# A change to a kernel

A Trainium2 kernel in Tile. Each change is traced through the code before it is run; then its result is given, and at the end why.

## The inputs

From the reference program:

~~~python
D_MODEL = 1024
BATCH = 1
SEQ = 1024
DEPTH = 1
ATT_HEADS = 8
ATT_KV_HEADS = 2
ATT_HEAD_DIM = 64
ATT_GROUP = ATT_HEADS // ATT_KV_HEADS
WINDOW = 128
ATT_BLOCK = 128
RET_HEADS = 4
RET_KEY_DIM = 128
RET_VAL_DIM = 256
RET_CHUNK = 128
D_FF = -(-8 * D_MODEL // (3 * 256)) * 256
EPS = 1e-6
ATT_Q_W = ATT_HEADS * ATT_HEAD_DIM
ATT_KV_W = ATT_KV_HEADS * ATT_HEAD_DIM
RET_QK_W = RET_HEADS * RET_KEY_DIM
RET_V_W = RET_HEADS * RET_VAL_DIM
IN_WIDTHS = (ATT_Q_W, ATT_KV_W, ATT_KV_W, RET_QK_W, RET_QK_W, RET_V_W, RET_V_W, D_MODEL, D_MODEL)
D_IN = sum(IN_WIDTHS)
HEAD_DIM = 64
D_MIX = D_MODEL
D_ATTN = D_MIX // 2
D_SGU = D_MIX - D_ATTN
N_ATTN_HEADS = D_ATTN // HEAD_DIM
N_SGU_GROUPS = D_SGU // HEAD_DIM
SGU_GROUP_DIM = D_SGU // N_SGU_GROUPS
D_IN_PROJ = 3 * D_ATTN + 2 * D_SGU
DILATED_BRANCHES = ((128, 1), (512, 4), (2048, 16))
SGU_CHUNK = 128
D_FF_2 = 4 * D_MODEL
N_REL_BUCKETS = 32
REL_MAX_DISTANCE = 1024
RMS_EPS = 1e-6
LN_EPS = 1e-5
NEG_INF = -1e30
def setup_inputs(seed=0):
    out = dict(first_inputs(seed))
    for name, value in second_inputs(seed + 1).items():
        if name != "x":
            out[name + "_2"] = value
    return out
def setup_inputs(seed=0):
    import zlib
    import numpy as np
    out = dict(_drawn_inputs(seed))
    spreads = {}
    factors = {'norm_mix': 2.763,
     'att_sinks': 28.688,
     'ret_gn_gain': 6.773,
     'norm_ffn': 3.451,
     'sgu_ln_b_2': 5.431}
    for name, (base, spread) in spreads.items():
        noise = np.random.default_rng([zlib.crc32(name.encode()), seed]).standard_normal(out[name].shape)
        drawn = base * np.exp(spread * noise) if base else spread * noise
        out[name] = __import__('jax').numpy.asarray(drawn.astype(out[name].dtype))
    for name, factor in factors.items():
        out[name] = (out[name] * factor).astype(out[name].dtype)
    return out
~~~

## The kernel

This version passes the check below. Parts that the changes do not touch are left out, as marked.

~~~python
from collections import deque
from contextlib import ExitStack
import numpy as np
import concourse.bass as bass
import concourse.tile as tile
from concourse import mybir
from concourse._compat import with_exitstack
F32 = mybir.dt.float32
F32R = mybir.dt.float32r
I32 = mybir.dt.int32
AF = mybir.ActivationFunctionType
ALU = mybir.AluOpType
PSUM = bass.MemoryType.PSUM
DRAM = bass.MemoryType.DRAM
P = 128
D = 1024
SEQ = 1024
NT = SEQ // P
DFF = 2816
DFF2 = 4096
EPS = 1e-6
LN_EPS = 1e-5
BIG = 3.0e38
O_AQ, O_AK, O_AV, O_RQ, O_RK, O_RV, O_RG, O_GA, O_GR = 0, 512, 640, 768, 1280, 1792, 2816, 3840, 4864
RET_LOG_G = np.log(1.0 - np.exp2(-5.0 - np.arange(4, dtype=np.float64)))
L_CLS = 512
L_BAND = 384
L_BIAS = L_CLS + L_BAND
# ... lines 29 to 48 left out
    def bucket(rel):
        n = np.abs(rel)
        nf = np.maximum(n, 1).astype(np.float32)
        large = 8 + (np.log(nf / np.float32(8)) / np.float32(np.log(128.0)) * np.float32(8)).astype(np.int32)
        large = np.minimum(large, 15)
        return np.where(rel > 0, 16, 0) + np.where(n < 8, n, large)
# ... lines 55 to 65 left out
            onehot[bucket(np.array(dl)), L_CLS + kk] = 1.0
            row[L_CLS + kk] = 0.0
    c["c_onehot"] = onehot
    c["c_row"] = row
    return c
class Act:
    def __init__(self, k, name, nkt):
        self.k, self.name, self.nkt = k, name, nkt
        self.t = {}
    def pair(self, kp, half):
        if (kp, half) not in self.t:
            self.t[(kp, half)] = (
                self.k.S(f"{self.name}h{kp}_{half}", [P, 2, 512], F32R),
                self.k.S(f"{self.name}l{kp}_{half}", [P, 2, 512], F32R),
            )
        return self.t[(kp, half)]
    def half(self, kt, half):
        h, l = self.t[(kt // 2, half)]
        return h[:, kt % 2, :], l[:, kt % 2, :]
    def tok(self, kt, t):
        h, l = self.t[(kt // 2, t // 4)]
        o = (t % 4) * P
        return h[:, kt % 2, o : o + P], l[:, kt % 2, o : o + P]
class Kern:
    NS = 44
    def __init__(self, ctx, tc, a):
        self.tc, self.nc, self.a = tc, tc.nc, a
        self.cp = ctx.enter_context(tc.tile_pool(name="cp", bufs=1))
        self.sp = ctx.enter_context(tc.tile_pool(name="sp", bufs=self.NS))
        self.rp = ctx.enter_context(tc.tile_pool(name="rp", bufs=2))
        self.hp = ctx.enter_context(tc.tile_pool(name="hp", bufs=5))
        self.mp = ctx.enter_context(tc.tile_pool(name="mp", bufs=24))
        self.pm = ctx.enter_context(tc.tile_pool(name="pm", bufs=5, space=PSUM))
        self.pt = ctx.enter_context(tc.tile_pool(name="pt", bufs=2, space=PSUM))
        self.pv = ctx.enter_context(tc.tile_pool(name="pv", bufs=1, space=PSUM))
        self.dp = ctx.enter_context(tc.tile_pool(name="dp", bufs=1, space=DRAM))
        self.n = 0
        self.pend, self.act = deque(), []
        self.chunks, self.pieces = [], []
        self.raw, self.raw_next, self.raw_live = {}, 0, 0
        self.n_split, self.n_used = 0, 0
        self.ready = {}
        self.ahead = 1
    def nm(self, s):
        self.n += 1
        return f"{s}_{self.n}"
    def S(self, name, shape=(P, 1024), dt=F32):
        return self.sp.tile(list(shape), dt, tag="s", name=self.nm(name))
    def H(self, name, shape=(P, 512), dt=F32):
        return self.hp.tile(list(shape), dt, tag="h", name=self.nm(name))
    def M(self, name, n):
        return self.mp.tile([P, 8], F32, tag="m", name=self.nm(name))[:, :n]
    def PM(self, name):
        return self.pm.tile([P, 512], F32, tag="mm", name=self.nm(name))
    def PS(self, name):
        return self.PM(name)
    def PT(self, name):
        return self.pt.tile([P, 4, P], F32, tag="tp", name=self.nm(name))
    def PV(self, name):
        return self.pv.tile([P, 512], F32, tag="pv", name=self.nm(name))
    def pump(self, new=1):
        for g in list(self.act):
            try:
                next(g)
            except StopIteration:
                self.act.remove(g)
        for _ in range(new):
            if not self.pend:
                break
            g = self.pend.popleft()
            try:
                next(g)
                self.act.append(g)
            except StopIteration:
                pass
    def drain(self, new=1):
        while self.pend or self.act:
            self.pump(new)
    def add_chunk(self, loads):
        self.chunks.append({"loads": loads, "left": 0})
        return len(self.chunks) - 1
    def add_piece(self, key, ck, shape, src):
        self.chunks[ck]["left"] += 1
        self.pieces.append((key, ck, shape, src))
    def load_raw(self, upto):
        while self.raw_next < len(self.chunks) and self.raw_next <= upto and self.raw_live < 2:
            ck = self.raw_next
            r = self.rp.tile([P, 2048], F32, tag="raw", name=self.nm("raw"))
            for dst, src in self.chunks[ck]["loads"]:
                self.nc.sync.dma_start(dst(r), src)
            self.raw[ck] = r
            self.raw_next += 1
            self.raw_live += 1
# ... lines 159 to 174 left out
    def tick(self):
        if self.n_split < len(self.pieces) and self.n_split - self.n_used < self.ahead:
            self.split_next()
    def get(self, key):
        while key not in self.ready:
            self.split_next()
        self.n_used += 1
        return self.ready.pop(key)
    def w_cols(self, w, kt0, nkt, c0, ncol):
        v = w[kt0 * P : (kt0 + nkt) * P, c0 : c0 + ncol].rearrange("(k p) c -> p k c", p=P)
        return (lambda r: r[:, : nkt * ncol].rearrange("p (k c) -> p k c", k=nkt)), v
    def t_chunk(self, w, c0, keys, kt0=0, nkt=8):
        ncol = P * len(keys)
        ck = self.add_chunk([self.w_cols(w, kt0, nkt, c0, ncol)])
        for u, key in enumerate(keys):
            def src(hi, lo, r, u=u):
                return hi, lo, r[:, : nkt * ncol].rearrange("p (k c) -> p k c", k=nkt)[:, :, u * P : (u + 1) * P]
            self.add_piece(key, ck, [P, nkt, P], src)
    def t2_chunk(self, wa, ca, wb, cb, keys):
        def load(s):
            return lambda r: r.rearrange("p (k s c) -> p k s c", k=8, s=2)[:, :, s, :]
        va = wa[:, ca : ca + P].rearrange("(k p) c -> p k c", p=P)
        vb = wb[:, cb : cb + P].rearrange("(k p) c -> p k c", p=P)
        ck = self.add_chunk([(load(0), va), (load(1), vb)])
        for u, key in enumerate(keys):
            def src(hi, lo, r, u=u):
                return hi, lo, r.rearrange("p (k s c) -> p k s c", k=8, s=2)[:, :, u, :]
            self.add_piece(key, ck, [P, 8, P], src)
    def m_chunk(self, w, kt0, nkt, c0, ncol, keys):
        ck = self.add_chunk([self.w_cols(w, kt0, nkt, c0, ncol)])
        n = nkt // len(keys)
        for u, key in enumerate(keys):
            def src(hi, lo, r, u=u):
                return hi, lo, r[:, : nkt * ncol].rearrange("p (k c) -> p k c", k=nkt)[:, u * n : (u + 1) * n, :]
            self.add_piece(key, ck, [P, n, ncol], src)
    def t_group(self, ps, w, X, half, kts, wk0=0, cs=0):
        nc = self.nc
        hi, lo = w
        n = len(kts)
        for i, kt in enumerate(kts):
            xh, xl = X.half(kt, half)
            wh, wl = hi[:, i + wk0, cs : cs + P], lo[:, i + wk0, cs : cs + P]
            nc.tensor.matmul(ps, wh, xh, start=(i == 0), stop=False)
            nc.tensor.matmul(ps, wh, xl, start=False, stop=False)
            nc.tensor.matmul(ps, wl, xh, start=False, stop=(i == n - 1))
    def t_unit(self, w, X, evac, kts=range(8)):
        for half in range(2):
            ps = self.PM("mm")
            self.t_group(ps, w, X, half, kts)
            self.tick()
            evac(half, ps)
            self.pump()
    def m_group(self, ps, X, t, ws):
        nc = self.nc
        n = len(ws)
        for i, (kt, wh, wl) in enumerate(ws):
            xh, xl = X.tok(kt, t)
            nc.tensor.matmul(ps, xh, wh, start=(i == 0), stop=False)
            nc.tensor.matmul(ps, xh, wl, start=False, stop=False)
            nc.tensor.matmul(ps, xl, wh, start=False, stop=(i == n - 1))
    def rstd(self, ssq, n, scale, eps):
        nc = self.nc
        v, s, r, u, w = (self.M(x, n) for x in ("rv", "rs", "rr", "ru", "rw"))
        ec = self.eps_col[eps]
        if n == 1:
            nc.scalar.activation(s, ssq, AF.Sqrt, bias=ec, scale=scale)
            nc.scalar.activation(v, ssq, AF.Identity, bias=ec, scale=scale)
            nc.vector.reciprocal(r, s)
            nc.scalar.activation(u, r, AF.Square)
            nc.scalar.activation(u, u, AF.Copy, scale=v)
            nc.scalar.activation(u, u, AF.Identity, bias=self.eps_col[1.5], scale=-0.5)
            nc.scalar.activation(w, u, AF.Copy, scale=r)
            return w
        nc.vector.tensor_scalar(v, ssq, scale, eps, op0=ALU.mult, op1=ALU.add)
        nc.scalar.activation(s, v, AF.Sqrt)
        nc.vector.reciprocal(r, s)
        nc.vector.tensor_tensor(u, r, r, ALU.mult)
        nc.vector.tensor_tensor(u, u, v, ALU.mult)
        nc.vector.tensor_scalar(u, u, -0.5, 1.5, op0=ALU.mult, op1=ALU.add)
        nc.vector.tensor_tensor(w, r, u, ALU.mult)
        return w
    def to_feat(self, xn, X, t):
        nc = self.nc
        o = (t % 4) * P
        for q in range(2):
            tp = self.PT("tp")
            for s in range(4):
                kt = 4 * q + s
                nc.tensor.transpose(tp[:, s, :], xn[:, kt * P : (kt + 1) * P], self.ident)
            for e in range(2):
                h, l = X.pair(2 * q + e, t // 4)
                nc.scalar.copy(h[:, :, o : o + P], tp[:, 2 * e : 2 * e + 2, :])
                nc.vector.tensor_tensor(
                    l[:, :, o : o + P], tp[:, 2 * e : 2 * e + 2, :], h[:, :, o : o + P].bitcast(F32), ALU.subtract)
    def norm_chain(self, xt, t, g_bc, X):
        nc = self.nc
        xn = self.S("xn")
        ssq = self.M("ssq", 1)
        nc.scalar.activation(xn, xt, AF.Square, accum_out=ssq)
        r = self.rstd(ssq, 1, 1.0 / D, EPS)
        nc.vector.scalar_tensor_tensor(xn, xt, r, g_bc, op0=ALU.mult, op1=ALU.mult)
        yield
        self.to_feat(xn, X, t)
    def bcast(self, name, ap, n=1024):
        t = self.S(name, [P, n])
        self.nc.sync.dma_start(t, ap.partition_broadcast(P))
        return t
    def plan(self):
        a = self.a
# ... lines 284 to 288 left out
            def load(s):
                return lambda r: r.rearrange("p (k s c) -> p k s c", k=8, s=2)[:, :, s, :]
            ck = self.add_chunk([(load(0), va), (load(1), vb)])
            for j in range(2):
                def src(hi, lo, r, j=j):
                    f = lambda t: t.rearrange("p k (s c) -> p k s c", s=2)
                    return f(hi), f(lo), r.rearrange("p (k s c) -> p k s c", k=8, s=2)[:, :, :, 64 * j : 64 * j + 64]
# ... lines 296 to 302 left out
        def ga_piece(i):
            if i // 2 not in ga_ck:
                ga_ck[i // 2] = self.add_chunk([self.w_cols(w_in, 0, 8, O_GA + 256 * (i // 2), 256)])
            def src(hi, lo, r, u=i % 2):
                return hi, lo, r.rearrange("p (k c) -> p k c", k=8)[:, :, u * P : (u + 1) * P]
            self.add_piece(f"ga{i}", ga_ck[i // 2], [P, 8, P], src)
        ao_ck = {}
        def ao_piece(i):
            c = i // 2
            if c not in ao_ck:
                loads = []
                for s in range(2):
                    v = wao[256 * s : 256 * s + 256, 512 * c : 512 * c + 512].rearrange("(k p) c -> p k c", p=64)
                    loads.append((lambda r, s=s: r[64 * s : 64 * s + 64].rearrange("p (k c) -> p k c", k=4), v))
                ao_ck[c] = self.add_chunk(loads)
            def src(hi, lo, r, u=i % 2):
                return hi, lo, r.rearrange("p (k c) -> p k c", k=4)[:, :, u * 256 : u * 256 + 256]
            self.add_piece(f"ao{i}", ao_ck[c], [P, 4, 256], src)
# ... lines 321 to 328 left out
        for half in range(2):
# ... lines 330 to 332 left out
                    def src(hi, lo, r, u=u):
                        return hi, lo, r.rearrange("p (k c) -> p k c", k=4)[:, :, u * 256 : u * 256 + 256]
                    self.add_piece(f"ro{half}_{2 * c + u}", ck, [P, 4, 256], src)
        def m_full(w, c0, key):
            for c in range(2):
                self.m_chunk(w, 4 * c, 4, c0, 512, [f"{key}_{2 * c}", f"{key}_{2 * c + 1}"])
# ... lines 339 to 360 left out
    def run(self):
        nc, a = self.nc, self.a
        self.plan()
        dp = self.dp
        self.ident = self.cp.tile([P, P], F32, name="ident")
        nc.sync.dma_start(self.ident, a["c_main"][:, 0:P])
        self.eps_col = {}
        for val in (EPS, LN_EPS, 1.5):
            self.eps_col[val] = self.cp.tile([P, 1], F32, name=self.nm("ec"))
            nc.vector.memset(self.eps_col[val], val)
        X = Act(self, "X", 8)
        xin = a["x"][0]
        g_mix = None
        for t in range(NT):
            xt = self.S("xt")
            nc.sync.dma_start(xt, xin[t * P : (t + 1) * P, :])
            if t == 0:
                g_mix = self.bcast("gmix", a["norm_mix"][0])
            self.pend.append(self.norm_chain(xt, t, g_mix, X))
            if t == 3:
                self.load_raw(10 ** 9)
            self.pump()
        dec = self.S("dec")
        nc.sync.dma_start(dec, a["c_main"][:, P : 9 * P])
        self.dect = [dec[:, P * h : P * (1 + h)] for h in range(4)]
        self.dq = [dec[:, P * (4 + h) : P * (5 + h)] for h in range(4)]
        self.dk = self.cp.tile([P, 4], F32, name="dk")
        nc.sync.dma_start(self.dk, a["c_main"][:, 9 * P :])
        self.drain()
        self.block1(X)
    def block1(self, X):
# ... lines 392 to 396 left out
        sink = self.cp.tile([P, 8], F32, name="sink")
        nc.sync.dma_start(sink, a["att_sinks"][0].partition_broadcast(P))
        nsink = self.cp.tile([P, 8], F32, name="nsink")
        nc.vector.tensor_scalar(nsink, sink, -1.0, None, op0=ALU.mult)
        self.sink, self.nsink = sink, nsink
        gnr = self.cp.tile([16, P], F32, name="gnr")
        nc.sync.dma_start(gnr[0:8, :], a["ret_gn_gain"][0].rearrange("(r c) -> r c", c=P))
        nc.sync.dma_start(gnr[8:16, :], a["sgu_b_2"][0])
        gcol = self.cp.tile([P, 16], F32, name="gcol")
# ... lines 406 to 414 left out
        def av_evac(h, ps):
            nc.scalar.copy(avt[:, 512 * h : 512 * h + 512], ps)
        def av_tr():
            for h in range(2):
                tp = self.PT("tp")
                for s in range(4):
                    t = 4 * h + s
                    nc.tensor.transpose(tp[:, s, :], avt[:, t * P : t * P + P], self.ident)
                nc.vector.tensor_copy(av[:, 512 * h : 512 * h + 512], tp.rearrange("p a b -> p (a b)"))
                yield
        self.t_unit(self.get("av"), X, av_evac)
        self.pend.append(av_tr())
        aq = []
        for t in range(4):
            q = self.S(f"aq{t}")
            aq.append(q)
            self.t_unit(self.get(f"aq{t}"), X, lambda h, ps: nc.vector.tensor_copy(q[:, 512 * h : 512 * h + 512], ps))
        self.drain()
        att = Act(self, "att", 4)
        for n in range(NT):
            for u in range(2):
                self.pend.append(self.att1_quad(n, u, aq, ak, av, att))
        gr_d = [dp.tile([P, 1024], F32, name=f"gr_d{i}") for i in range(8)]
        rg_d = [dp.tile([P, 1024], F32, name=f"rg_d{i}") for i in range(8)]
        for i in range(8):
            st = self.S("grs")
            self.t_unit(self.get(f"gr{i}"), X, lambda h, ps: nc.scalar.activation(
                st[:, 512 * h : 512 * h + 512], ps, AF.Tanh, scale=0.5))
            nc.sync.dma_start(gr_d[i], st)
        for i in range(8):
            st = self.S("rgs")
            def ev(h, ps):
                sl = st[:, 512 * h : 512 * h + 512]
                nc.scalar.activation(sl, ps, AF.Tanh, scale=0.5)
                nc.vector.scalar_tensor_tensor(sl, sl, 1.0, ps, op0=ALU.add, op1=ALU.mult)
            self.t_unit(self.get(f"rg{i}"), X, ev)
            nc.sync.dma_start(rg_d[i], st)
        self.drain()
        m_d = [dp.tile([P, 1024], F32, name=f"m_d{i}") for i in range(8)]
        ao = None
        for i in range(8):
            wga = self.get(f"ga{i}")
            if i % 2 == 0:
                ao = self.get(f"ao{i // 2}")
            st = self.S("m1")
            for half in range(2):
                pg = self.PM("ga")
                self.t_group(pg, wga, X, half, range(8))
                self.tick()
                tg = self.H("tg")
                nc.scalar.activation(tg, pg, AF.Tanh, scale=0.5)
                po = self.PM("ao")
                self.t_group(po, ao, att, half, range(4), cs=P * (i % 2))
                self.tick()
                nc.vector.scalar_tensor_tensor(st[:, 512 * half : 512 * half + 512], tg, 1.0, po, op0=ALU.add, op1=ALU.mult)
            nc.sync.dma_start(m_d[i], st)
        self.ret = Act(self, "ret", 8)
        for h in range(4):
            qd, kT = self.S("qd"), self.S("kT")
            v = [self.S("rv") for _ in range(2)]
            def q_ev(half, ps):
                nc.vector.tensor_tensor(
                    qd[:, 512 * half : 512 * half + 512].rearrange("p (c i) -> p c i", i=P),
                    ps.rearrange("p (c i) -> p c i", i=P),
                    self.dq[h][:, None, :].to_broadcast([P, 4, P]), ALU.mult)
# ... lines 480 to 483 left out
            for tt in range(4):
# ... lines 485 to 488 left out
                nc.scalar.copy(v[tt // 2][:, 512 * (tt % 2) : 512 * (tt % 2) + 512], ps)
                self.pump()
            self.drain()
            self.queue_retention(h, qd, kT, v, rg_d)
        MG = Act(self, "mg", 8)
        part = []
        for rnd in range(2):
            ro = None
            for i in range(8):
# ... lines 498 to 506 left out
                for half in range(2):
# ... lines 508 to 511 left out
                    g = self.H("g")
                    nc.vector.scalar_tensor_tensor(g, tr[:, sl], 1.0, ps, op0=ALU.add, op1=ALU.mult)
                    if rnd == 0:
                        nc.vector.tensor_tensor(m[:, sl], m[:, sl], g, ALU.add)
                    else:
                        nc.vector.tensor_tensor(g, m[:, sl], g, ALU.add)
                        hi, lo = MG.pair(i // 2, half)
                        nc.scalar.copy(hi[:, i % 2, :], g)
                        nc.vector.tensor_tensor(lo[:, i % 2, :], g, hi[:, i % 2, :].bitcast(F32), ALU.subtract)
                    self.pump()
            if rnd == 0:
                self.drain()
        res = []
        xin = a["x"][0]
        g_ffn = self.bcast("gffn", a["norm_ffn"][0])
        X2 = Act(self, "h1", 8)
        for ch in range(2):
            ws = [self.get(f"wo{ch}_{s}") for s in range(4)]
            wl = [(kt, ws[kt // 2][0][:, kt % 2, :], ws[kt // 2][1][:, kt % 2, :]) for kt in range(8)]
            for t in range(NT):
                if ch == 0:
                    xt = self.S("xt")
                    nc.sync.dma_start(xt, xin[t * P : (t + 1) * P, :])
                    res.append(xt)
                ps = self.PM("wo")
                self.m_group(ps, MG, t, wl)
                if ch == 0 or t >= 6:
                    self.tick()
                sl = res[t][:, 512 * ch : 512 * ch + 512]
                nc.vector.scalar_tensor_tensor(sl, ps, 0.5, sl, op0=ALU.mult, op1=ALU.add)
                if ch == 1:
                    self.pend.append(self.norm_chain(res[t], t, g_ffn, X2))
                self.pump()
        self.ffn1(X2, res)
    def ffn1(self, X, res):
        nc, a, dp = self.nc, self.a, self.dp
        x2_d = [dp.tile([P, 1024], F32, name=f"x2_d{t}") for t in range(NT)]
        Z = Act(self, "h2", 8)
        gf, gm = None, None
        self.ahead = 2
        for ci, (k0, n) in enumerate(self.ffn_chunks):
            last = ci == len(self.ffn_chunks) - 1
            mid = Act(self, "mid", n)
            for i in range(n):
                wg, wu = self.get(f"g{k0 + i}"), self.get(f"u{k0 + i}")
                for half in range(2):
                    if half == 1 and ci == 0 and i == 0:
                        self.drain()
                    pg = self.PM("g")
                    self.t_group(pg, wg, X, half, range(8))
                    self.tick()
                    sg = self.H("sg")
                    nc.scalar.activation(sg, pg, AF.Silu)
                    self.pump()
                    pu = self.PM("u")
                    self.t_group(pu, wu, X, half, range(8))
                    self.tick()
# ... lines 569 to 572 left out
                    nc.vector.tensor_tensor(lo[:, i % 2, :], f, hi[:, i % 2, :].bitcast(F32), ALU.subtract)
                    self.pump()
            if ci == 2:
                self.bias_build()
            if last:
                gf = self.bcast("gf", a["final_norm"])
                gm = self.bcast("gm", a["g_pre_mix_2"][0])
            for ch in range(2):
                ws = [self.get(f"d{k0}_{ch}_{s}") for s in range(n // 2)]
                wl = [(kt, ws[kt // 2][0][:, kt % 2, :], ws[kt // 2][1][:, kt % 2, :]) for kt in range(n)]
                for t in range(NT):
                    ps = self.PM("d")
                    self.m_group(ps, mid, t, wl)
                    self.tick()
                    sl = res[t][:, 512 * ch : 512 * ch + 512]
                    nc.vector.tensor_tensor(sl, ps, sl, ALU.add)
                    if last and ch == 1:
                        self.pend.append(self.final_chain(res[t], t, gf, gm, x2_d[t], Z))
                    self.pump()
        self.block2(Z, x2_d)
    def final_chain(self, xt, t, gf, gm, x2_d, Z):
        nc = self.nc
        xn = self.S("xn")
        ssq = self.M("ssq", 1)
        nc.scalar.activation(xn, xt, AF.Square, accum_out=ssq)
        r = self.rstd(ssq, 1, 1.0 / D, EPS)
        nc.vector.scalar_tensor_tensor(xt, xt, r, gf, op0=ALU.mult, op1=ALU.mult)
        nc.sync.dma_start(x2_d, xt)
        yield
        ssq = self.M("ssq", 1)
        nc.scalar.activation(xn, xt, AF.Square, accum_out=ssq)
        r = self.rstd(ssq, 1, 1.0 / D, EPS)
        nc.vector.scalar_tensor_tensor(xn, xt, r, gm, op0=ALU.mult, op1=ALU.mult)
        yield
        self.to_feat(xn, Z, t)
    def att1_quad(self, n, u, aq, ak, av, att):
        nc = self.nc
        nk = P if n == 0 else 2 * P
        nh = nk // P
        k0 = max(0, (n - 1) * P)
        c0 = 2 * P - nk
        sc = [self.PS("sc") for _ in range(2)]
        for j in range(2):
            for s in range(2):
                pr = slice(64 * s, 64 * s + 64)
                nc.tensor.matmul(sc[s][:, 256 * j : 256 * j + nk], aq[2 * u + j][pr, n * P : n * P + P],
                                 ak[pr, k0 : k0 + nk], start=True, stop=True)
        z = self.S("z", [P, 4, 256])
        nm, den, es = self.M("nm", 4), self.M("den", 4), self.M("es", 4)
        for s in range(2):
            for j in range(2):
                h, x = 4 * s + 2 * u + j, 2 * s + j
                nc.vector.tensor_tensor_reduce(
                    out=z[:, x, :nk], in0=sc[s][:, 256 * j : 256 * j + nk], in1=self.alibi[h][:, c0:], scale=-0.125,
                    scalar=self.nsink[:, h : h + 1], op0=ALU.add, op1=ALU.min, accum_out=nm[:, x : x + 1])
                nc.scalar.activation(z[:, x, :nk], z[:, x, :nk], AF.Exp, bias=nm[:, x : x + 1], scale=-1.0,
                                     accum_out=den[:, x : x + 1])
        sk = self.sink.rearrange("p (s r) -> p s r", s=2)[:, :, 2 * u : 2 * u + 2]
        nc.vector.tensor_tensor(es.rearrange("p (s r) -> p s r", s=2), nm.rearrange("p (s r) -> p s r", s=2), sk, ALU.add)
        nc.scalar.activation(es, es, AF.Exp)
        nc.vector.tensor_tensor(den, den, es, ALU.add)
        nc.vector.reciprocal(den, den)
        yield
        pT = self.S("pT", [P, 8, P])
        for s in range(2):
# ... lines 638 to 642 left out
            if s == 0:
                nc.scalar.copy(dst, tp[:, : 2 * nh, :])
            else:
                nc.vector.tensor_copy(dst, tp[:, : 2 * nh, :])
        yield
        pv = self.PV("pv")
        for s in range(2):
# ... lines 650 to 656 left out
        nc.vector.tensor_tensor(
            at.rearrange("p j s d -> p s j d"), pv[:, 0:256].rearrange("p (s j d) -> p s j d", s=2, j=2),
            den.rearrange("p (s j) -> p s j", s=2)[:, :, :, None].to_broadcast([P, 2, 2, 64]), ALU.mult)
        yield
        tp = self.PT("tp")
        for j in range(2):
# ... lines 663 to 667 left out
    def queue_retention(self, h, qd, kT, v, rg_d):
        nc = self.nc
        gc = float(np.exp(RET_LOG_G[h] * 128.0))
        st = {"S": None, "o": [None, None], "mv": None}
        g_dec = self.dect[h]
        def chunk(c):
            cs = slice(c * P, c * P + P)
            vc = v[c // 4][:, 256 * (c % 4) : 256 * (c % 4) + 256]
            tp = self.PT("tp")
            nc.tensor.matmul(tp[:, 0, :], kT[:, cs], qd[:, cs], start=True, stop=True)
            if c < 7:
                nc.tensor.transpose(tp[:, 1, :], kT[:, cs], self.ident)
            sd = self.H("sd", [P, 2, P])
            nc.vector.tensor_tensor(sd[:, 0, :], tp[:, 0, :], g_dec, ALU.mult)
            if c < 7:
                nc.vector.tensor_scalar(sd[:, 1, :], tp[:, 1, :], self.dk[:, h : h + 1], None, op0=ALU.mult)
            yield
            if c % 4 == 0:
                st["o"][c // 4] = self.S("ro", [P, 4, 256])
            if c == 0:
                st["mv"] = self.mp.tile([P, 8, 2], F32, tag="mv", name=self.nm("mv"), bufs=4)
            po = self.PS("po")[:, 0:256]
            nc.tensor.matmul(po, sd[:, 0, :], vc, start=True, stop=(c == 0))
            if c > 0:
                nc.tensor.matmul(po, qd[:, cs], st["S"], start=False, stop=True)
            if c < 7:
                kv = self.PV("kv")[:, 0:256]
                nc.tensor.matmul(kv, sd[:, 1, :], vc, start=True, stop=True)
                new = self.hp.tile([P, 256], F32, tag="st", name=self.nm("st"), bufs=2)
                if c == 0:
                    nc.vector.tensor_copy(new, kv)
                else:
                    nc.vector.scalar_tensor_tensor(new, st["S"], gc, kv, op0=ALU.mult, op1=ALU.add)
                st["S"] = new
            o = st["o"][c // 4][:, c % 4, :]
            nc.scalar.copy(o, po)
            bs = self.M("bs", 6)
            nc.vector.bn_stats(bs, o)
            nc.vector.bn_aggr(st["mv"][:, c, :], bs)
        def finish():
            r = self.rstd(st["mv"][:, :, 1], 8, 1.0, EPS)
            sg = [self.S("sgr") for _ in range(2)]
            for f in range(2):
                nc.sync.dma_start(sg[f], rg_d[2 * h + f])
            for c in range(8):
                o = st["o"][c // 4][:, c % 4, :]
                nc.vector.tensor_scalar(o, o, st["mv"][:, c, 0:1], r[:, c : c + 1], op0=ALU.subtract, op1=ALU.mult)
                if c % 4 == 3:
                    yield
            for half in range(2):
                for f in range(2):
                    tp = self.PT("tp")
                    for s in range(4):
                        nc.tensor.transpose(tp[:, s, :], st["o"][half][:, s, f * P : f * P + P], self.ident)
                    raw = self.H("rr")
                    nc.vector.scalar_tensor_tensor(
                        raw, tp.rearrange("p a b -> p (a b)"), self.gn2[:, 2 * h + f : 2 * h + f + 1],
                        sg[f][:, 512 * half : 512 * half + 512], op0=ALU.mult, op1=ALU.mult)
                    hi, lo = self.ret.pair(h, half)
                    nc.scalar.copy(hi[:, f, :], raw)
                    nc.vector.tensor_tensor(lo[:, f, :], raw, hi[:, f, :].bitcast(F32), ALU.subtract)
                    yield
        for c in range(8):
            self.pend.append(chunk(c))
        self.pend.append(finish())
    def bias_build(self):
        nc, a, dp = self.nc, self.a, self.dp
        rb = self.cp.tile([32, 8], F32, name="rb")
# ... lines 736 to 740 left out
        R = self.S("R", [8, L_BIAS])
        for lo, hi in ((0, L_CLS), (L_CLS, L_BIAS)):
            ps = self.PS("bias")
            nc.tensor.matmul(ps[0:8, : hi - lo], rb, oh[:, lo:hi], start=True, stop=True)
            nc.vector.scalar_tensor_tensor(R[:, lo:hi], ps[0:8, : hi - lo], 8.0, rw[:, lo:hi], op0=ALU.mult, op1=ALU.add)
        d1 = dp.tile([8, L_BIAS], F32, name="bias_d1")
        nc.sync.dma_start(d1, R)
        d2 = dp.tile([8, P, L_BIAS], F32, name="bias_d2")
        nc.sync.dma_start(d2, bass.AP(tensor=d1.tensor, offset=d1.offset, ap=[[L_BIAS, 8], [0, P], [1, L_BIAS]]))
        self.bias_d = d2
    def bias_load(self, off, n, name):
        d2 = self.bias_d
        per = 1024 // n
        tiles = []
        for h0 in range(0, 8, per):
            m = min(per, 8 - h0)
            t = self.S(name, [P, m, n])
            src = bass.AP(tensor=d2.tensor, offset=d2.offset + h0 * P * L_BIAS + off + 127,
                          ap=[[L_BIAS - 1, P], [P * L_BIAS, m], [1, n]])
            self.nc.sync.dma_start(t, src)
            tiles += [t[:, i, :] for i in range(m)]
        return tiles
    def block2(self, Z, x2_d):
        nc, a, dp = self.nc, self.a, self.dp
        self.ahead = 4
        v_d = dp.tile([SEQ, 512], F32, name="v_d")
        def pieces(key):
            ws = [self.get(f"{key}_{s}") for s in range(4)]
            return [(kt, ws[kt // 2][0][:, kt % 2, :], ws[kt // 2][1][:, kt % 2, :]) for kt in range(8)]
        wl = pieces("v")
        for t in range(NT):
            if t == 4:
                self.drain()
            ps = self.PM("v")
            self.m_group(ps, Z, t, wl)
            self.tick()
            vt = self.H("vt")
            nc.scalar.copy(vt, ps)
            nc.sync.dma_start(v_d[t * P : (t + 1) * P, :], vt)
            self.pump()
        zv = [self.S("zv", [P, 2, 512]) for _ in range(4)]
        zu = [self.S("zu", [P, 2, 512]) for _ in range(4)]
        mv = self.mp.tile([P, 8, 2], F32, tag="mv", name="lnmv", bufs=4)
        wl = pieces("zv")
        for t in range(NT):
            ps = self.PM("zv")
            self.m_group(ps, Z, t, wl)
# ... lines 788 to 791 left out
            nc.vector.bn_stats(bs, o)
            nc.vector.bn_aggr(mv[:, t, :], bs)
        wsr = self.S("wsr", [P, 8, P])
        nc.sync.dma_start(wsr, a["sgu_w_2"][0].rearrange("g t s -> t g s"))
# ... lines 796 to 799 left out
        wl = pieces("zu")
        for t in range(NT):
            ps = self.PM("zu")
            self.m_group(ps, Z, t, wl)
            self.tick()
            nc.scalar.activation(zu[t // 2][:, t % 2, :], ps, AF.Gelu_apprx_tanh)
        r = self.rstd(mv[:, :, 1], 8, 1.0, LN_EPS)
        wsT = self.S("wsT", [P, 8, P])
        for q in range(2):
# ... lines 809 to 812 left out
        MX = Act(self, "mx", 8)
        for t in range(NT):
            self.pend.append(self.sgu_tile(t, zv, zu, mv, r, lng, lnb, wsT, MX))
        qs, ks = [], []
        for i in range(4):
# ... lines 818 to 820 left out
        for i in range(4):
# ... lines 822 to 829 left out
            self.t_unit(self.get(f"k{i}"), Z, lambda h, ps: nc.scalar.copy(k[:, 512 * h : 512 * h + 512], ps))
        self.drain()
        cls_d = dp.tile([SEQ, 528], F32, name="cls_d")
        for c in range(4):
# ... lines 834 to 841 left out
        bb = self.bias_load(L_CLS, 256, "bb")
        self.drain()
        for n in range(NT):
            co = self.S("co", [P, 528])
            ca = self.S("ca", [P, 528])
            nc.sync.dma_start(ca, cls_d[n * P : n * P + P, :])
            for u in range(2):
                self.pend.append(self.dil_quad("b", n, u, qs, ks, vb, bb, co, None, ca, MX))
            self.pump()
            self.pump()
        self.drain()
        gpo = self.bcast("gpo", a["g_post_mix_2"][0])
        gpf = self.bcast("gpf", a["g_pre_ffn_2"][0])
        x3_d = [dp.tile([P, 1024], F32, name=f"x3_d{t}") for t in range(NT)]
        ys, xs = [], []
        sq = self.mp.tile([P, 8, 2], F32, tag="mv", name="msq", bufs=4)
        X3 = Act(self, "h3", 8)
        self.ahead = 2
        for ch in range(2):
            wl = pieces(f"wp{ch}")
            for t in range(NT):
                if ch == 0:
                    ys.append(self.S("y"))
                else:
                    xt = self.S("x2")
                    nc.sync.dma_start(xt, x2_d[t])
                    xs.append(xt)
# ... lines 869 to 875 left out
                nc.scalar.activation(junk, sl, AF.Square, accum_out=sq[:, t, ch : ch + 1])
                if ch == 1:
                    self.pend.append(self.post_chain(ys[t], xs[t], t, sq, gpo, gpf, x3_d[t], X3))
                self.pump()
        self.ffn2(X3, x3_d)
    def post_chain(self, y, xt, t, sq, gpo, gpf, x3_d, X3):
        nc = self.nc
        ssq = self.M("ssq", 1)
        nc.vector.tensor_tensor(ssq, sq[:, t, 0:1], sq[:, t, 1:2], ALU.add)
        r = self.rstd(ssq, 1, 1.0 / D, EPS)
        nc.vector.scalar_tensor_tensor(y, y, r, gpo, op0=ALU.mult, op1=ALU.mult)
        nc.vector.tensor_tensor(xt, xt, y, ALU.add)
        nc.sync.dma_start(x3_d, xt)
        yield
        ssq = self.M("ssq", 1)
        nc.scalar.activation(y, xt, AF.Square, accum_out=ssq)
        r = self.rstd(ssq, 1, 1.0 / D, EPS)
        nc.vector.scalar_tensor_tensor(y, xt, r, gpf, op0=ALU.mult, op1=ALU.mult)
        yield
        self.to_feat(y, X3, t)
    def ffn2(self, X, x3_d):
        nc, a = self.nc, self.a
        ys, xs = [], {}
        gpo = None
        self.ahead = 2
        for c in range(8):
            mid = Act(self, "mid2", 4)
            for i in range(4):
                w = self.get(f"f{4 * c + i}")
                for half in range(2):
                    if half == 1 and c == 0 and i == 0:
                        self.drain()
                    ps = self.PM("f")
                    self.t_group(ps, w, X, half, range(8))
                    self.tick()
                    rl = self.H("rl")
                    nc.scalar.activation(rl, ps, AF.Relu)
                    f = self.H("f")
                    nc.vector.tensor_tensor(f, rl, rl, ALU.mult)
                    hi, lo = mid.pair(i // 2, half)
                    nc.scalar.copy(hi[:, i % 2, :], f)
                    nc.vector.tensor_tensor(lo[:, i % 2, :], f, hi[:, i % 2, :].bitcast(F32), ALU.subtract)
                    self.pump()
            if c == 7:
                gpo = self.bcast("gpo2", a["g_post_ffn_2"][0])
            for ch in range(2):
                ws = [self.get(f"e{c}_{ch}_{s}") for s in range(2)]
                wl = [(kt, ws[kt // 2][0][:, kt % 2, :], ws[kt // 2][1][:, kt % 2, :]) for kt in range(4)]
                for t in range(NT):
                    if c == 0 and ch == 0:
                        ys.append(self.S("y2"))
                    if c == 7 and ch == 1:
                        xs[t] = self.S("x3")
                        nc.sync.dma_start(xs[t], x3_d[t])
# ... lines 930 to 933 left out
                    if c == 0:
                        nc.vector.tensor_copy(sl, ps)
                    else:
                        nc.vector.tensor_tensor(sl, ps, sl, ALU.add)
                    if c == 7 and ch == 1:
                        self.pend.append(self.out_chain(ys[t], xs[t], t, gpo))
                    self.pump()
        self.drain()
    def out_chain(self, y, xt, t, gpo):
        nc = self.nc
        junk = self.S("junk")
        ssq = self.M("ssq", 1)
        nc.scalar.activation(junk, y, AF.Square, accum_out=ssq)
        r = self.rstd(ssq, 1, 1.0 / D, EPS)
        nc.vector.scalar_tensor_tensor(y, y, r, gpo, op0=ALU.mult, op1=ALU.mult)
        nc.vector.tensor_tensor(y, y, xt, ALU.add)
        nc.sync.dma_start(self.a["out"][0][t * P : (t + 1) * P, :], y)
        yield
    def sgu_tile(self, t, zv, zu, mv, r, lng, lnb, wsT, MX):
        nc = self.nc
        z, g = zv[t // 2][:, t % 2, :], zu[t // 2][:, t % 2, :]
        nc.vector.tensor_scalar(z, z, mv[:, t, 0:1], r[:, t : t + 1], op0=ALU.subtract, op1=ALU.mult)
        nc.vector.tensor_tensor(z, z, lng, ALU.mult)
        nc.vector.tensor_tensor(z, z, lnb, ALU.add)
        yield
        ps = self.PS("sgu")
        for q in range(8):
            nc.tensor.matmul(ps[:, 64 * q : 64 * q + 64], wsT[:, q, :], z[:, 64 * q : 64 * q + 64], start=True, stop=True)
        m = self.H("mx", [P, 8, 64])
        nc.vector.tensor_tensor(m, ps.rearrange("p (g c) -> p g c", g=8),
                                self.sgub[:, :, None].to_broadcast([P, 8, 64]), ALU.add)
        m2 = m.rearrange("p g c -> p (g c)")
        nc.vector.tensor_tensor(m2, m2, g, ALU.mult)
        yield
        self.tr4(m2, MX, 2, t)
    def tr4(self, m2, MX, kp0, t):
        nc = self.nc
        tp = self.PT("tp")
        for s in range(4):
            nc.tensor.transpose(tp[:, s, :], m2[:, s * P : s * P + P], self.ident)
        o = (t % 4) * P
        for e in range(2):
            hi, lo = MX.pair(kp0 + e, t // 4)
            nc.scalar.copy(hi[:, :, o : o + P], tp[:, 2 * e : 2 * e + 2, :])
            nc.vector.tensor_tensor(
                lo[:, :, o : o + P], tp[:, 2 * e : 2 * e + 2, :], hi[:, :, o : o + P].bitcast(F32), ALU.subtract)
    def dil_quad(self, kind, where, u, qs, ks, vt, bias, co, cls_d, ca=None, MX=None):
        nc = self.nc
        if kind == "c":
            c, qb = where
            q0, k0, step, nk, b0 = c + 512 * qb, c, 4, 256, 128 - 128 * qb
            segs = [(0, P, vt[c][:, 0, :]), (P, P, vt[c][:, 1, :])]
        else:
            n = where
            lo, hi = max(0, P * n - 64), min(SEQ, P * n + 192)
# ... lines 989 to 994 left out
        for j in range(2):
            for s in range(2):
                pr = slice(64 * s, 64 * s + 64)
                nc.tensor.matmul(
                    sc[s][:, 256 * j : 256 * j + nk], qs[2 * u + j][pr, q0 : q0 + step * (P - 1) + 1 : step],
                    ks[2 * u + j][pr, k0 : k0 + step * (nk - 1) + 1 : step], start=True, stop=True)
        z = self.S("z", [P, 4, 256])
        for s in range(2):
            for j in range(2):
                h, x = 4 * u + 2 * j + s, 2 * j + s
                nmc = co[:, 520 + h : 521 + h]
                nc.vector.tensor_tensor_reduce(
                    out=z[:, x, :nk], in0=sc[s][:, 256 * j : 256 * j + nk], in1=bias[h][:, b0 : b0 + nk], scale=-0.125,
                    scalar=BIG, op0=ALU.add, op1=ALU.min, accum_out=nmc)
                nc.scalar.activation(z[:, x, :nk], z[:, x, :nk], AF.Exp, bias=nmc, scale=-1.0,
                                     accum_out=co[:, 512 + h : 513 + h])
        yield
        pT = self.S("pT", [P, 8, P])
        for g in range(2):
# ... lines 1014 to 1017 left out
            if kind == "c" or segs[0][1] == segs[1][1]:
                if g == 0:
                    nc.scalar.copy(pT[:, 0:4, :], tp)
                else:
                    nc.vector.tensor_copy(pT[:, 4:8, :], tp)
            else:
                for e, (o, w, _) in enumerate(segs):
                    src = tp.rearrange("p (x e) q -> p x e q", e=2)[0:w, :, e, :]
                    dst = pT[:, 4 * g : 4 * g + 4, :].rearrange("p (x e) q -> p x e q", e=2)[0:w, :, e, :]
                    if g == 0:
                        nc.scalar.copy(dst, src)
                    else:
                        nc.vector.tensor_copy(dst, src)
        yield
        pv = self.PV("pv")
        for x in range(4):
# ... lines 1034 to 1043 left out
        if u == 0:
            return
        yield
        t = where
        d = self.mp.tile([P, 2, 8], F32, tag="d2", name=self.nm("d2"), bufs=4)
        e = self.mp.tile([P, 2, 8], F32, tag="d2", name=self.nm("d2"), bufs=4)
# ... lines 1050 to 1055 left out
        nc.vector.tensor_tensor(d[:, 1, :], e[:, 1, :], co[:, 512:520], ALU.mult)
        nc.vector.tensor_tensor(rc, d[:, 0, :], d[:, 1, :], ALU.add)
        nc.vector.reciprocal(rc, rc)
        nc.vector.tensor_tensor(e, e, rc[:, None, :].to_broadcast([P, 2, 8]), ALU.mult)
        for s, src in enumerate((ca, co)):
            v3 = src[:, 0:512].rearrange("p (h d) -> p h d", h=8)
            nc.vector.tensor_tensor(v3, v3, e[:, s, :, None].to_broadcast([P, 8, 64]), ALU.mult)
        nc.vector.tensor_tensor(co[:, 0:512], co[:, 0:512], ca[:, 0:512], ALU.add)
        yield
        self.tr4(co[:, 0:512], MX, 0, t)
@with_exitstack
def kernel_body(ctx: ExitStack, tc: tile.TileContext, args: dict):
    with tc.manual_schedule():
        Kern(ctx, tc, args).run()
_INS = ['x', 'norm_mix', 'w_in', 'att_sinks', 'ret_gn_gain', 'w_att_o', 'w_ret_o', 'w_out', 'norm_ffn', 'w_gate',
        'w_up', 'w_down', 'final_norm', 'g_pre_mix_2', 'w_in_2', 'sgu_ln_g_2', 'sgu_ln_b_2', 'sgu_w_2', 'sgu_b_2',
        'w_out_2', 'g_post_mix_2', 'g_pre_ffn_2', 'w_ff1_2', 'w_ff2_2', 'g_post_ffn_2', 'rel_bias_2']
_OUT = (1, 1024, 1024)
def kernel(**inputs):
# ... lines 1075 to 1078 left out
    data = {name: np.ascontiguousarray(inputs[name]) for name in _INS}
    data.update(_constants())
    for name, arr in data.items():
        arrays[f"in_{name}_dram"] = arr
        args[name] = nc.dram_tensor(f"in_{name}_dram", arr.shape, mybir.dt.from_np(arr.dtype), kind="ExternalInput").ap()
    args["out"] = nc.dram_tensor("out_0_dram", _OUT, F32, kind="ExternalOutput").ap()
# ... lines 1085 to 1089 left out
~~~

## The check

Each version is built for the chip and then run in the instruction-level simulator with its race detector on. The run must end, and the outputs must be finite and agree with the reference within bounds. A version can fail by a data race, a semaphore race, a deadlock, NaN or inf, wrong values, a read of memory that it has not written, or a refusal by the build. The simulator fills memory that was never written with NaN and refuses most reads of bytes that still belong to an earlier tile. Tile gives a tile its slot at its first write; tiles of one tag take their slots in the order in which the code first writes them, while other ready work may be reordered; a deadlock over slots is found when the kernel is built.

## Change 1, to the kernel above

~~~diff
--- before.py
+++ after.py
@@ -233,25 +233,31 @@
             nc.tensor.matmul(ps, xh, wl, start=False, stop=False)
             nc.tensor.matmul(ps, xl, wh, start=False, stop=(i == n - 1))
     def rstd(self, ssq, n, scale, eps):
+        g = self.rstd_steps(ssq, n, scale, eps)
+        while True:
+            try:
+                next(g)
+            except StopIteration as e:
+                return e.value
+    def rstd_steps(self, ssq, n, scale, eps):
         nc = self.nc
         v, s, r, u, w = (self.M(x, n) for x in ("rv", "rs", "rr", "ru", "rw"))
         ec = self.eps_col[eps]
+        nc.scalar.activation(s, ssq, AF.Sqrt, bias=ec, scale=scale)
+        nc.scalar.activation(v, ssq, AF.Identity, bias=ec, scale=scale)
+        yield
+        nc.vector.reciprocal(r, s)
         if n == 1:
-            nc.scalar.activation(s, ssq, AF.Sqrt, bias=ec, scale=scale)
-            nc.scalar.activation(v, ssq, AF.Identity, bias=ec, scale=scale)
-            nc.vector.reciprocal(r, s)
             nc.scalar.activation(u, r, AF.Square)
             nc.scalar.activation(u, u, AF.Copy, scale=v)
             nc.scalar.activation(u, u, AF.Identity, bias=self.eps_col[1.5], scale=-0.5)
             nc.scalar.activation(w, u, AF.Copy, scale=r)
-            return w
-        nc.vector.tensor_scalar(v, ssq, scale, eps, op0=ALU.mult, op1=ALU.add)
-        nc.scalar.activation(s, v, AF.Sqrt)
-        nc.vector.reciprocal(r, s)
-        nc.vector.tensor_tensor(u, r, r, ALU.mult)
-        nc.vector.tensor_tensor(u, u, v, ALU.mult)
-        nc.vector.tensor_scalar(u, u, -0.5, 1.5, op0=ALU.mult, op1=ALU.add)
-        nc.vector.tensor_tensor(w, r, u, ALU.mult)
+        else:
+            nc.vector.tensor_tensor(u, r, r, ALU.mult)
+            nc.vector.tensor_tensor(u, u, v, ALU.mult)
+            nc.vector.tensor_scalar(u, u, -0.5, 1.5, op0=ALU.mult, op1=ALU.add)
+            nc.vector.tensor_tensor(w, r, u, ALU.mult)
+        yield
         return w
     def to_feat(self, xn, X, t):
         nc = self.nc
@@ -271,7 +277,7 @@
         xn = self.S("xn")
         ssq = self.M("ssq", 1)
         nc.scalar.activation(xn, xt, AF.Square, accum_out=ssq)
-        r = self.rstd(ssq, 1, 1.0 / D, EPS)
+        r = yield from self.rstd_steps(ssq, 1, 1.0 / D, EPS)
         nc.vector.scalar_tensor_tensor(xn, xt, r, g_bc, op0=ALU.mult, op1=ALU.mult)
         yield
         self.to_feat(xn, X, t)
@@ -595,13 +601,13 @@
         xn = self.S("xn")
         ssq = self.M("ssq", 1)
         nc.scalar.activation(xn, xt, AF.Square, accum_out=ssq)
-        r = self.rstd(ssq, 1, 1.0 / D, EPS)
+        r = yield from self.rstd_steps(ssq, 1, 1.0 / D, EPS)
         nc.vector.scalar_tensor_tensor(xt, xt, r, gf, op0=ALU.mult, op1=ALU.mult)
         nc.sync.dma_start(x2_d, xt)
         yield
         ssq = self.M("ssq", 1)
         nc.scalar.activation(xn, xt, AF.Square, accum_out=ssq)
-        r = self.rstd(ssq, 1, 1.0 / D, EPS)
+        r = yield from self.rstd_steps(ssq, 1, 1.0 / D, EPS)
         nc.vector.scalar_tensor_tensor(xn, xt, r, gm, op0=ALU.mult, op1=ALU.mult)
         yield
         self.to_feat(xn, Z, t)
@@ -705,7 +711,7 @@
             nc.vector.bn_stats(bs, o)
             nc.vector.bn_aggr(st["mv"][:, c, :], bs)
         def finish():
-            r = self.rstd(st["mv"][:, :, 1], 8, 1.0, EPS)
+            r = yield from self.rstd_steps(st["mv"][:, :, 1], 8, 1.0, EPS)
             sg = [self.S("sgr") for _ in range(2)]
             for f in range(2):
                 nc.sync.dma_start(sg[f], rg_d[2 * h + f])
@@ -882,14 +888,14 @@
         nc = self.nc
         ssq = self.M("ssq", 1)
         nc.vector.tensor_tensor(ssq, sq[:, t, 0:1], sq[:, t, 1:2], ALU.add)
-        r = self.rstd(ssq, 1, 1.0 / D, EPS)
+        r = yield from self.rstd_steps(ssq, 1, 1.0 / D, EPS)
         nc.vector.scalar_tensor_tensor(y, y, r, gpo, op0=ALU.mult, op1=ALU.mult)
         nc.vector.tensor_tensor(xt, xt, y, ALU.add)
         nc.sync.dma_start(x3_d, xt)
         yield
         ssq = self.M("ssq", 1)
         nc.scalar.activation(y, xt, AF.Square, accum_out=ssq)
-        r = self.rstd(ssq, 1, 1.0 / D, EPS)
+        r = yield from self.rstd_steps(ssq, 1, 1.0 / D, EPS)
         nc.vector.scalar_tensor_tensor(y, xt, r, gpf, op0=ALU.mult, op1=ALU.mult)
         yield
         self.to_feat(y, X3, t)
@@ -944,11 +950,10 @@
         junk = self.S("junk")
         ssq = self.M("ssq", 1)
         nc.scalar.activation(junk, y, AF.Square, accum_out=ssq)
-        r = self.rstd(ssq, 1, 1.0 / D, EPS)
+        r = yield from self.rstd_steps(ssq, 1, 1.0 / D, EPS)
         nc.vector.scalar_tensor_tensor(y, y, r, gpo, op0=ALU.mult, op1=ALU.mult)
         nc.vector.tensor_tensor(y, y, xt, ALU.add)
         nc.sync.dma_start(self.a["out"][0][t * P : (t + 1) * P, :], y)
-        yield
     def sgu_tile(self, t, zv, zu, mv, r, lng, lnb, wsT, MX):
         nc = self.nc
         z, g = zv[t // 2][:, t % 2, :], zu[t // 2][:, t % 2, :]
~~~

### Trace

1. The diff, hunk by hunk.
 - `rstd` becomes a loop that exhausts a new generator, `rstd_steps`. It touches tag "m" (24 slots).
 - In `rstd_steps` the n == 8 path now gets `s` and `v` from two ScalarE activations with bias `ec`. A yield follows `v`, and another follows `w`.
 - `norm_chain` takes `r` by `yield from`: two more yields, so `xn`, `xt` (tag "s") live longer.
 - `final_chain` has two such places: four more yields before `to_feat(xn, Z, t)`.
 - `finish` has one place, ahead of the `sgr` loads.
 - `post_chain` has two places: four more yields before `to_feat(y, X3, t)`.
 - `out_chain` has one place, and its trailing yield goes.

2. Operands of the n == 8 path. Input `mv[:, :, 1]` is [P, 8] in SBUF, `ec` is a [P, 1] fp32 column, and the scale is 1.0. The keys are EPS from `finish` and LN_EPS from `block2`; `for val in (EPS, LN_EPS, 1.5)` fills both by memset before any use. The value is sqrt(var + eps), and `v` is var + eps, the same quantities as before. The Trainium skill's ScalarE page gives ACTIVATE as func(scale * in + bias), which agrees. The arithmetic stands.

3. Return values. `rstd` catches StopIteration and returns `e.value`, which is `w`. `yield from` delivers the same `w`. `out_chain` without its last yield is still a generator because of `yield from`, so `pump` can step it. Nothing is lost.

4. Does `finish` read `mv` too early? `pump` first steps every generator in `self.act`, then starts one from `self.pend`. Chunk 7 starts at pump k. At pump k+1 it runs `bn_aggr` for c = 7, and only afterwards does `finish` start in that pump. All eight columns are written first, just as before.

5. Slots of tag "m". One `rstd_steps` has 5 tiles plus `ssq`. Chain t writes `ssq`, `s`, `v` at pump t, then `r`, `u`, `w` at t+1, and `w` is read at t+2. With two rstd stages in each chain, about 12 tiles are first written per pump and each lives at most into the next pump. The 24 slots cover that.

6. Timing of `norm_chain` in `block1`. The append is followed by a pump, so chain t starts at pump t. `w` is written at t+1, the scaled `xn` at t+2, and `to_feat` runs at t+3 (formerly t+1). After pump 7, chains 0 to 4 are finished. `ffn1` reads `X.half(kt, 0)`, tokens tiles 0 to 3, before its `self.drain()` at half == 1. Chain 3 finished at pump 6, so half 0 is complete. In `run`, `self.drain()` comes before `block1`.

7. Timing of `final_chain`. The steps are: t `s`, `v`; t+1 `w`; t+2 x2 store; t+3 `s`, `v`; t+4 `w`; t+5 scaled `xn`; t+6 `to_feat`. After pump 7, chains 0 and 1 are done. `block2` reads Z by tile: `self.m_group(ps, Z, t, wl)`, with a pump after each t. t = 0 and t = 1 are covered. Pump 8, at the end of t = 0, finishes chain 2; pump 9 finishes chain 3 before t = 3; t = 4 drains first. Each read has its write earlier in the code, though with a margin of only one pump for t = 2.

8. Timing of `post_chain`. It has the same seven steps, so `to_feat(y, X3, t)` comes at pump t+6 (formerly t+2). The ch == 1 loop appends chain t and pumps, for t = 0..7:
 - pump 0: chain 0 starts.
 - pump 3: chain 0 squares `xt`; chain 3 starts.
 - pump 6: chain 0 runs `to_feat`.
 - pump 7: chain 1 runs `to_feat`; chain 2 has only scaled `y`; chain 3 has just written `w`.
 Then `self.ffn2(X3, x3_d)` is called directly.

9. Does something finish chains 2 and 3 before the first read of X3? `ffn2` with c = 0, i = 0, half = 0 calls `self.get("f0")` and then `self.t_group(ps, w, X, half, range(8))`. `X.half(kt, 0)` returns `h[:, kt % 2, :]`, all 512 columns, token tiles 0 to 3. Columns 256 to 511 come from `o = (t % 4) * P` with t = 2 and 3. The drain sits under `if half == 1 and c == 0 and i == 0`, after half 0, and `self.pump()` follows the matmuls. The body of `split_next` and the lines 869 to 875 are left out; no printed line pumps between pump 7 and this group. Previously chain 3 ran `to_feat` at pump 5, so that group was safe.

10. What the group then sees. Chain 0's `X.pair(kp, 0)` created all eight half-0 tiles and wrote columns 0:128; chain 1 wrote 128:256. The dictionary lookup succeeds, so no Python error stops the build. The matmul is traced before chains 2 and 3 write their columns, so those later writes are ordered after it as writes following a read. The tensor engine therefore reads bytes of the new tile that were not written, in a slot that earlier tiles of tag "s" used.

11. Slots of tag "s" around it, since a build deadlock would come first. At pump 6, where X3 takes 8: `ys` 8, live `xs` 4 (chains 3 to 6), `gpo` and `gpf` 2, wp pieces 8 if they sit in this tag, and MX only its second half, 8, because tokens 0 to 3 were last read at t = 3. That is 38 of 44, with room for a little lookahead. In the wo phase MG's first half is likewise free by pump 3. `ffn_chunks` is left out, so the `final_chain` total cannot be formed; no cycle appears on the printed lines.

12. Weighing. Steps 2 to 7 close. Step 9 is certain on every schedule that follows the code order: half 0 of h3 is read with two of its four token tiles unwritten. NaN in the output would be a consequence of that read, and a slot deadlock has no printed support. The forecast is a failure by reading unwritten or stale tile bytes at the first matmul group of `ffn2`.

Verdict before the run: it reads memory that it has not written, or goes out of bounds (chance of passing: 4 in 100).

### Result

The version read memory that it had not written, or went out of bounds.

~~~text
RuntimeError: Attempt to read data for sbuf tensor h3h0_0_2362_14950 (id: 1537) accessed memory that's potentially conflicting with
  - mxl0_0_2103_13659 (line 113, id: 1359)
~~~

## Trying a fix

Steps 9 and 10 found it. The read tile h3h0_0_2362_14950 (id 1537) is X3's first half-0 tile; mxl0_0_2103_13659 (line 113, id 1359) is the former MX tile there. Chains 2 and 3 need pumps 8 and 9 before `ffn2`; other printed readers are already covered.

~~~diff
--- before.py
+++ after.py
@@ -884,4 +884,6 @@
                     self.pend.append(self.post_chain(ys[t], xs[t], t, sq, gpo, gpf, x3_d[t], X3))
                 self.pump()
+        self.pump()
+        self.pump()
         self.ffn2(X3, x3_d)
     def post_chain(self, y, xt, t, sq, gpo, gpf, x3_d, X3):
~~~

Pump 8 runs `to_feat` of chain 2 and pump 9 that of chain 3, so all 512 columns of half 0 are written before the first group. Chains 4 to 7 still end by the drain before half 1. The two pumps create no tile of tag "s", since chain 4 opens half 1 only at pump 10, and the failing version already built. A later fault that the stopped run hid remains a small risk. Chance of passing: 94 in 100.

The patched version passed the check.

The pass confirms that the two added pumps close the reported read and that no second fault lay behind it in the check; the patched version was not run on a chip. The patch cures the fault and keeps every line of the change. The pumps also step chains 4 to 7 ahead of the first group. Two pumps are enough only while `post_chain` has at most six yields.

## Why change 1 failed

The rule comes from the checker and the code: for a matmul such as this one, the bytes of a tile must be written before the traced point that reads them. In the passing kernel this read was safe because `post_chain` had only two yields: chain 3 reached `to_feat` at pump 5, inside the ch == 1 loop.

On a chip (not run) the code puts the matmul ahead of those writes, so it would multiply leftover mx bytes: wrong results.

The trace in hindsight. The forecast before the first run was right. Steps 8 and 9 decided it: their pump count and the half-0 read ahead of the drain recount correctly.

Step 11 is false: "live `xs` 4 (chains 3 to 6)". `xt` is last read in `nc.vector.scalar_tensor_tensor(y, xt, r, gpf`, at pump t+5, so when chain 0 writes X3 at pump 6, chains 1 to 6 still need theirs: 6. "That is 38 of 44" becomes 40 on the same other terms.

That total also rested on the unprinted `split_next` for the wp pieces. Step 11 also left the `final_chain` total open, because `ffn_chunks` is not printed. The failing run settles that the build reached a program, so no slot deadlock came first, and the patched version passed as well.

To carry over. When yields are added to generators that a pump advances one step per call, recount at which pump the last step writes its tile, and check that the first consumer's whole read, here four token tiles at once, comes after it or after a drain that precedes that read.
